# A change to a kernel

A Trainium2 kernel in raw Bass. Each change is traced through the code before it is run; then its result is given, and at the end why.

## The inputs

From the reference program:

~~~python
D_MODEL = 1024
BATCH = 1
SEQ = 256
DEPTH = 2
HEAD_DIM = 64
HGRN_WIDTH = D_MODEL // 4
HGRN_HEADS = HGRN_WIDTH // HEAD_DIM
HGRN_KEY_DIM = HEAD_DIM
HGRN_VAL_DIM = HEAD_DIM
HGRN_KEY_WIDTH = HGRN_HEADS * HGRN_KEY_DIM
HGRN_CHUNK = 64
ATTN_WIDTH = 3 * D_MODEL // 8
ATTN_HEADS = ATTN_WIDTH // HEAD_DIM
DILATED_PAIRS = ((128, 1), (512, 4), (2048, 16))
ATTN_BLOCK = 128
NUM_BUCKETS = 32
MAX_DISTANCE = 2048
SSM_WIDTH = D_MODEL - HGRN_WIDTH - ATTN_WIDTH
SSM_HEADS = SSM_WIDTH // HEAD_DIM
SSM_GROUPS = 2
SSM_STATE = 128
SSM_CONV = 4
SSM_CHUNK = 64
SSM_CONV_CH = SSM_WIDTH + 2 * SSM_GROUPS * SSM_STATE
MIX_WIDTH = HGRN_WIDTH + ATTN_WIDTH + SSM_WIDTH
IN_SIZES = (HGRN_KEY_WIDTH, HGRN_KEY_WIDTH, HGRN_WIDTH, HGRN_WIDTH, ATTN_WIDTH, ATTN_WIDTH, ATTN_WIDTH, SSM_WIDTH, SSM_CONV_CH, SSM_HEADS)
IN_COLS = 2 * HGRN_KEY_WIDTH + 2 * HGRN_WIDTH + 3 * ATTN_WIDTH + SSM_WIDTH + SSM_CONV_CH + SSM_HEADS
PEER_HEADS = 8
PEER_NKEYS = 128
PEER_DKEY = 128
def setup_inputs(seed=0):
    out = dict(first_inputs(seed))
    for name, value in second_inputs(seed + 1).items():
        if name != "x":
            out[name + "_2"] = value
    return out
def setup_inputs(seed=0):
    import zlib
    import numpy as np
    out = dict(_drawn_inputs(seed))
    spreads = {}
    factors = {'hgrn_norm_w': 6.446,
     'q_norm_w': 8.0,
     'k_norm_w': 8.0,
     'rel_bias': 3.554,
     'ssm_d': 5.503,
     'ssm_norm_w': 3.073,
     'ffn_norm_w': 8.0,
     'peer_w_query': 2.682,
     'peer_sub_keys': 2.692,
     'peer_down': 2.978,
     'peer_up': 2.681,
     'norm_mix_2': 4.598,
     'norm_ffn_2': 2.954,
     'norm_final_2': 8.21,
     'rg_conv_b_2': 3.059,
     'rg_b_a_2': 29.031,
     'rg_b_x_2': 22.028,
     'nsa_b_gate_2': 64.0,
     'nsa_pe_k_2': 64.0,
     'nsa_pe_v_2': 64.0}
    for name, (base, spread) in spreads.items():
        noise = np.random.default_rng([zlib.crc32(name.encode()), seed]).standard_normal(out[name].shape)
        drawn = base * np.exp(spread * noise) if base else spread * noise
        out[name] = jnp.asarray(drawn.astype(out[name].dtype))
    for name, factor in factors.items():
        out[name] = (out[name] * factor).astype(out[name].dtype)
    return out
~~~

## The kernel

This version passes the check below. Parts that the changes do not touch are left out, as marked.

~~~python
from contextlib import ExitStack
import numpy as np
import concourse.bass as bass
from concourse import mybir
F32 = mybir.dt.float32
U32 = mybir.dt.uint32
U8 = mybir.dt.uint8
ALU = mybir.AluOpType
ACT = mybir.ActivationFunctionType
AX = mybir.AxisListType
P = 128
T = 256
TT = T // P
D = 1024
KD = D // P
DEPTH = 2
HD = 64
SLOT = KD * 512
SLOTS = 3
EPS = 1e-6
U_I, U_G, U_Q, U_K, U_V, U_Z = 0, 256, 512, 896, 1280, 1664
IN_ORDER = (0, 5, 6, 1, 2, 3, 4)
AH = 6
SH = 6
SG = 2
PH = 8
TOPK = 16
NKEYS = 128
HYBRID_BLOCKS = 11
NSA_BLOCKS = 9
RG_BLOCKS_N = 7
STEPS_MLP = 32
RING = 4
NEG = -1.0e30
NUM_BUCKETS = 32
MAX_DISTANCE = 2048
NH = 16
NG = 4
NC = 15
ROWS = 64 * 3 + 384 + 6
COLS = 8 + 8 + 28 + 7 + 1
DT_TOK = 160
GT0, GT1 = 192, 160
HALF = NKEYS // 2
GROUPS = DT_TOK // 8
TILES0, TILES1 = 64, 32
TILES = TILES0 + TILES1
GBUF = 4
GATE_AT = tuple(1 + 3 * n for n in range(GROUPS))
TILES_HEAD = 4
TILES_AT = [2, 1, 2, 1, 2] * (GROUPS // 5) + [2, 2, 1, 2, 2] * (GROUPS // 5)
PAIRS = NKEYS
class Chain:
    def __init__(self, eng, sem):
        self.eng, self.sem, self.n = eng, sem, 0
    def add(self, ins):
        self.n += 1
        ins.then_inc(self.sem, 1)
    def sync(self):
        self.eng.wait_ge(self.sem, self.n)
    def link(self, ins):
        self.add(ins)
        self.sync()
def program(nc, I, out):
    ctx = ExitStack()
    with ctx:
        def sb(n, s, d=F32):
            return ctx.enter_context(nc.sbuf_tensor(n, s, d))
        ring = sb("weight_ring", [P, SLOTS * SLOT])
        X = sb("residual", [P, TT, D])
        HT = sb("hidden_T", [P, KD, T])
        arena = sb("arena", [P, 32768])
        ident = sb("identity", [P, P])
        hmask = sb("level_masks", [P, 8, P], U8)
        causal = sb("causal_T", [P, P])
# ... lines 76 to 90 left out
        bank = [ctx.enter_context(nc.psum_tensor(f"bank{i}", [P, 512], F32)) for i in range(8)]
        class Places:
            def __init__(self, at=0):
                self.at = at
            def __call__(self, *dims):
                n = int(np.prod(dims))
                v = arena[:, self.at:self.at + n]
                self.at += n
                assert self.at <= 32768, self.at
                if len(dims) == 1:
                    return v
                names = "abcde"[:len(dims)]
                return v.rearrange(f"p ({' '.join(names)}) -> p {' '.join(names)}",
                                   **{c: s for c, s in zip(names[1:], dims[1:])})
        at = Places()
        QC = at(512)
        U = at(TT, 2048)
        XC = at(7, T)
        DT = at(T)
        MIX = at(TT, D)
        TOEP = at(AH, T)
        QK, SQ = at(TT, 12, HD), at(TT, 12, HD)
        QKT = at(6, T)
        PR = at(AH, 384)
        PT = at(AH, 3, P)
        SHARED_AT = at.at
        GE, LC, reset, BC = at(512), at(512), at(512), at(512)
        EX_AT = at.at
        EX = at(8, 512)
        KEY_AT = at.at
        KEY = at(512)
        QL, KL = at(2, 512), at(2, 512)
        AD_AT = at.at
        AD = at(TT, 4, P)
        AX01 = at(4, P)
        OH, OS, GS = at(TT, 4, HD), at(TT, 4, HD), at(TT, 4, HD)
        sel = at(SH, P)
        at2 = Places(SHARED_AT)
        ones, dtv, cum, tmp1, tmp2, tmp3, tmp4 = (at2(T) for _ in range(7))
        assert at2.at <= EX_AT
        at2 = Places(EX_AT)
        XV, XA = at2(7, T), at2(7, T)
        assert at2.at <= KEY_AT
        at2 = Places(EX_AT)
        YS, YQ = at2(TT, 384), at2(TT, 384)
        assert at2.at <= EX_AT + 7 * T
        at2 = Places(KEY_AT)
        XS, XD = at2(TT, SH, HD), at2(TT, SH, HD)
        GT = at2(SG, 384)
        assert at2.at <= AD_AT
        at2 = Places(AD_AT)
        DEC = at2(SH, 384)
        ZS = U[:, :, U_Z:U_Z + 384]
        score_bank = lambda h: bank[(6, 7, 4, 5)[h % 4]]
        at4 = Places()
        XN = at4(TT, D)
        JUNK = at4(TT, D)
        HACT = arena[:, 0:NKEYS * DT_TOK].rearrange("p (n t) -> p n t", t=DT_TOK)
        OT = arena[:, 0:KD * DT_TOK].rearrange("p (k t) -> p k t", t=DT_TOK)
        at4 = Places(HALF * DT_TOK)
        CAND = at4(TT, PH, 256)
        V16, I16, I16F = at4(TT, 16, 16), at4(TT, 16, 16), at4(TT, 16, 16)
        TS, POS, PA, PB = at4(TT, PH, 16), at4(TT, PH, 16), at4(TT, PH, 16), at4(TT, PH, 16)
        N1, N2 = at4(TT, PH, 16), at4(TT, PH, 16)
        PAF, PBF = at4(TT, PH, 16), at4(TT, PH, 16)
        assert at4.at <= NKEYS * DT_TOK
        at4 = Places(NKEYS * DT_TOK)
        PAIR = at4(GBUF, 2 * D)
        ACC, GX = at4(2, D), at4(2, D)
        at4 = Places(NKEYS * DT_TOK)
        S1 = at4(TT, 16, NKEYS)
        QT = at4(PH, T)
        EQ = Places(NKEYS * DT_TOK)(TT, PH, 16, 16)
        at5 = Places(2 * TT * D)
        YG, XB, XR, RG_R, RG_I, RG_T, RG_V, RG_A = (at5(KD, T) for _ in range(8))
        rcol = at5(80)
        rt = at5(8, 8)
        at6 = Places(2 * TT * D)
        Q8 = at6(KD, T)
        ZC = at6(4, T)
        KS = at6(2, NG, T)
        VS = at6(2, TT, 256)
        GATE = at6(TT, 48)
        GV = at6(NH, 6)
        SB = at6(2, 800)
        PTN = at6(2, 1024)
        OA = at6(TT, D)
        dcon = at6(414)
        valid = at6(TT)
        pe_T = at6(2, 32)
        W2 = at6(2, HD)
        HID = at6(2, 2, 30)
        CBIAS = at6(4)
        KC = at6(60)
        VC = at6(4, HD)
        ncol = at6(16)
        nrow = at6(48 + D)
        scratch = ring[:, 2 * SLOT:3 * SLOT]
        IT = scratch[:, 0:3 * DT_TOK].rearrange("p (w t) -> p w t", t=DT_TOK)
        OH1 = scratch[:, 576:576 + 2048].rearrange("p (s t n) -> p s t n", s=2, n=P)
        OH2 = scratch[:, 2624:2624 + 1024].rearrange("p (s t n) -> p s t n", s=2, n=HALF)
        act_g = scratch[:, 768:1280].rearrange("p (s n) -> p s n", n=T)
        act_c = scratch[:, 1280:2304].rearrange("p (s n) -> p s n", n=T)
        SST = stat[:, 0:24]
        HST = stat[:, 160:184]
        YST = stat[:, 184:196]
        names = (
            "block_loaded0 block_loaded1 block_loaded2 params_loaded sel_loaded "
            "norm_squares norm_mean norm_root norm_scaled norm_turned norm_hidden "
            "proj_done proj_out_act proj_out_dve "
            "gate_exp forget_ready log_forget hgrn_taken ssm_taken mix_part level_exponent level_decay level_qk level_scores level_kept "
            "hgrn_product hgrn_mean hgrn_root hgrn_silu "
            "toeplitz_loaded qk_mean qk_root qk_normed qk_turned qk_T att_scores att_negmax att_probs att_turned "
            "att_PT att_product "
            "conv_done xbc_act dt_bent dt_exp a_exp cum_done small_turned small_T group_scores group_kept "
            "xs_turned xs_ready cum_rows decay_exponent decay_ready decayed_scores ssm_product z_silu ssm_mean ssm_root "
            "mix_turned mix_T out_added "
            "key_scores scores_copied gate_bent gate_exp_ready choice_ready choice_turned choice_T "
            "onehots_ready gates_product zeros_ready hidden_kept gated routing_done pack_ready "
            "pair_dot pair_act pair_weight pair_added pair_rows down_done down_copied back_turned "
            "step_loaded0 step_loaded1 step_loaded2 step_loaded3 step_used hidden_ready hidden_act hidden_gated "
            "stream_added stage_done act_chain dve_chain pe_chain "
            "rg_gates rg_gate_act rg_half rg_tanh rg_root_in rg_root rg_state "
            "cmp_hidden cmp_bias cmp_biased cmp_act cmp_out cmp_copied nsa_scores nsa_biased nsa_negmax nsa_probs nsa_scaled "
            "nsa_turned nsa_PT nsa_product nsa_copied nsa_gates nsa_loaded final_out"
        ).split()
        S = {n: ctx.enter_context(nc.semaphore(n)) for n in names}
        const_loaded = ctx.enter_context(nc.semaphore("const_loaded"))
        bias_product = ctx.enter_context(nc.semaphore("bias_product"))
        masks_ready = ctx.enter_context(nc.semaphore("masks_ready"))
        bounds_exp = ctx.enter_context(nc.semaphore("bounds_exp"))
        bounds_done = ctx.enter_context(nc.semaphore("bounds_done"))
        bias_ready = ctx.enter_context(nc.semaphore("bias_ready"))
        bias_stored = ctx.enter_context(nc.semaphore("bias_stored"))
        section_done = ctx.enter_context(nc.semaphore("section_done"))
        section_open = ctx.enter_context(nc.semaphore("section_open"))
        section_passed = ctx.enter_context(nc.semaphore("section_passed"))
        pack_moved = ctx.enter_context(nc.semaphore("pack_moved"))
        pair_loaded = [ctx.enter_context(nc.semaphore(f"pair_loaded{i}")) for i in range(GBUF)]
        out_stored = ctx.enter_context(nc.semaphore("out_stored"))
        toep_dram = nc.dram_tensor("distance_bias_scratch", (AH, 384), F32, kind="Internal").ap()
        block = ctx.enter_context(nc.Block())
        def section_end(eng, n):
            eng.drain().then_inc(section_done, 1)
            eng.wait_ge(section_open, n + 1)
            eng.sem_inc(section_passed, 1)
        class Stages:
            def __init__(self, eng):
                self.eng, self.n = eng, 0
            def end(self):
                self.n += 1
                self.eng.drain().then_inc(S["stage_done"], 1)
                self.eng.wait_ge(S["stage_done"], 3 * self.n)
                self.eng.drain()
        @block.sync
        def _(sp):
            def dense(blocks, load):
                for b in range(blocks):
                    if b >= SLOTS:
                        sp.wait_ge(S["proj_done"], 2 * (b - SLOTS + 1))
                    s = b % SLOTS
                    sp.dma_start(ring[:, s * SLOT:(s + 1) * SLOT], load(b)).then_inc(S[f"block_loaded{s}"], 16)
            def stream(blocks, steps, load):
                sp.wait_ge(S["proj_done"], 2 * blocks)
                for r in range(RING):
                    sp.dma_start(ring[:, r * 2048:(r + 1) * 2048], load(r)).then_inc(S[f"step_loaded{r}"], 16)
                with sp.Fori(1, steps // RING) as it:
                    for r in range(RING):
                        sp.wait_ge(S["step_used"], it * RING + (r - RING + 1))
                        sp.dma_start(ring[:, r * 2048:(r + 1) * 2048], load(it * RING + r)).then_inc(
                            S[f"step_loaded{r}"], 16)
            def peer(blocks, load):
                for i in range(PAIRS):
                    r = i % RING
                    if i < RING:
                        sp.wait_ge(S["proj_done"], 2 * blocks - 2 + i // 2 * 2)
                    elif i < PAIRS // 2 + RING:
                        sp.wait_ge(S["hidden_ready"], 2 * (i - RING + 1))
                    else:
                        sp.wait_ge(S["step_used"], i - RING + 1 - PAIRS // 2)
                    sp.dma_start(ring[:, r * 2048:(r + 1) * 2048], load(i)).then_inc(S[f"step_loaded{r}"], 16)
            def section_clear(n):
                sp.wait_ge(section_done, n * 4 + 4)
                sp.sem_inc(section_passed, 1)
                for name in names:
                    sp.sem_clear(S[name])
                sp.drain().then_inc(section_open, 1)
            for dst, name in ((ident, "c_ident"), (arena[:, 30300:31324].rearrange("p (l t) -> p l t", t=P), "c_masks"), (causal, "c_causal"), (anti, "c_anti"),
                              (iota, "c_iota"), (lball, "lower_bounds_in")):
                sp.dma_start(dst[:], I[name]).then_inc(const_loaded, 16)
            sp.dma_start(X[:], I["x"].rearrange("b (t p) d -> p (b t) d", p=P)).then_inc(const_loaded, 16)
            sp.dma_start(arena[0:NUM_BUCKETS + 1, 31600:31600 + AH], I["rel_bias_aug"]).then_inc(const_loaded, 16)
            sp.dma_start(arena[0:NUM_BUCKETS + 1, 31700:31700 + 384], I["c_bucket"]).then_inc(const_loaded, 16)
            sp.wait_ge(bias_ready, 1)
            sp.dma_start(toep_dram, arena[0:AH, 32200:32200 + 384]).then_inc(bias_stored, 16)
            sp.wait_ge(bias_stored, 16)
            for l in range(DEPTH):
                dense(HYBRID_BLOCKS, lambda b: I["dense_h"][l, b])
                peer(HYBRID_BLOCKS, lambda i: I["experts"][l, i])
                section_clear(l)
            dense(RG_BLOCKS_N, lambda b: I["dense_rg"][b])
            stream(RG_BLOCKS_N, STEPS_MLP, lambda i: I["mlp"][0, i])
            section_clear(DEPTH)
            dense(NSA_BLOCKS, lambda b: I["dense_nsa"][b])
            stream(NSA_BLOCKS, STEPS_MLP, lambda i: I["mlp"][1, i])
            sp.wait_ge(S["final_out"], TT)
            sp.dma_start(out["y"].rearrange("b (t p) d -> p (b t) d", p=P), XN).then_inc(out_stored, 16)
            sp.wait_ge(out_stored, 16)
        @block.tensor
        def _(pe):
            mm = nc.tensor.matmul
            stages = Stages(pe)
            def turn(o, i, n=P):
                return nc.tensor.transpose(o, i, ident[0:n, 0:n])
            def norm(count):
                for tt in range(TT):
                    pe.wait_ge(S["norm_scaled"], count * TT + tt + 1)
                    for kq in range(2):
                        for k in range(4):
                            last = turn(bank[tt * 2 + kq][:, k * P:(k + 1) * P],
                                        XN[:, tt, (kq * 4 + k) * P:(kq * 4 + k + 1) * P])
                        last.then_inc(S["norm_turned"], 1)
            def turn_rows(src, turned):
                for tt in range(TT):
                    for kq in range(2):
                        for k in range(4):
                            last = turn(bank[tt * 2 + kq][:, k * P:(k + 1) * P],
                                        src[:, tt, (kq * 4 + k) * P:(kq * 4 + k + 1) * P])
                        last.then_inc(turned, 1)
            def blk(b):
                s = b % SLOTS
                pe.wait_ge(S[f"block_loaded{s}"], 16 * (b // SLOTS + 1))
                if b >= 2:
                    pe.wait_ge(S["proj_out_act"], b - 1)
                    pe.wait_ge(S["proj_out_dve"], b - 1)
                return ring[:, s * SLOT:(s + 1) * SLOT].rearrange("p (k n) -> p k n", k=KD)
            def rows(b, src, n=512, between={}):
                w = blk(b)
                for tt in range(TT):
                    for k in range(KD):
                        last = mm(bank[4 + 2 * (b % 2) + tt][:, 0:n], src[:, k, tt * P:(tt + 1) * P], w[:, k, 0:n],
                                  start=k == 0, stop=k == KD - 1)
                        if k < KD - 1 and (tt, k) in between:
                            between[tt, k]()
                    last.then_inc(S["proj_done"], 1)
            def columns(b, tiles=4, small=0, between={}):
                w = blk(b)
                for j in range(tiles + bool(small)):
                    m = P if j < tiles else small
                    for k in range(KD):
                        last = mm(bank[4 + 2 * (b % 2) + j // 2][0:m, (j % 2) * T:(j % 2 + 1) * T],
                                  w[:, k, j * P:j * P + m], HT[:, k, :], start=k == 0, stop=k == KD - 1)
                        if k < KD - 1 and (j, k) in between:
                            between[j, k]()
                    if j % 2:
                        last.then_inc(S["proj_done"], 1)
            def stream(steps):
                outs = [bank[4 + o] for o in range(4)]
                def up(i, r):
                    pe.wait_ge(S[f"step_loaded{r}"], i * (16 // RING) + 16 if isinstance(i, int) else i * 4 + 16)
                    for k in range(KD):
                        last = mm(bank[r % 2][:, 0:T], ring[:, r * 2048 + k * P:r * 2048 + (k + 1) * P], HT[:, k, :],
                                  start=k == 0, stop=k == KD - 1)
                    last.then_inc(S["hidden_ready"], 1)
                def down(i, r):
                    pe.wait_ge(S["hidden_gated"], i + (r + 1))
                    for o in range(4):
                        last = mm(outs[o][:], act_c[:, r, (o // 2) * P:(o // 2 + 1) * P],
                                  ring[:, r * 2048 + 1024 + (o % 2) * 512:r * 2048 + 1024 + (o % 2 + 1) * 512],
                                  start=False, stop=False)
                    last.then_inc(S["step_used"], 1)
                pe.wait_ge(S["zeros_ready"], 1)
                for o in range(4):
                    mm(outs[o][:], zrow[:, 0:P], zrow[:], start=True, stop=False)
                up(0, 0)
                up(0, 1)
                with pe.Fori(0, steps // RING - 1) as it:
                    for r in range(RING):
                        down(it * RING, r)
                        up(it * RING + (RING if r + 2 >= RING else 0), (r + 2) % RING)
                i = steps - RING
                for r in range(RING):
                    down(i, r)
                    if r + 2 < RING:
                        up(i, r + 2)
                for o in range(4):
                    last = mm(outs[o][:], zrow[:, 0:P], zrow[:], start=False, stop=True)
                last.then_inc(S["step_used"], 1)
            pe.wait_ge(const_loaded, 16 * 9)
            mm(bank[0][0:AH, 0:384], arena[0:NUM_BUCKETS + 1, 31600:31600 + AH], arena[0:NUM_BUCKETS + 1, 31700:31700 + 384],
               start=True, stop=True).then_inc(bias_product, 1)
            def hybrid():
                norm(0)
                def level(lv):
                    pe.wait_ge(S["level_qk"], lv + 1)
                    if lv == 0:
                        pe.wait_ge(S["proj_out_act"], 1)
                    if lv >= 2:
                        pe.wait_ge(S["level_kept"], lv - 1)
                    for tt in range(TT if lv < 8 else 1):
                        for h in range(4):
                            r, c = 64 * (h % 2), (h // 2) * T
                            q = (QC if lv == 0 else QL[:, lv % 2, :])[r:r + 64, :]
                            kk = (KEY if lv == 0 else KL[:, lv % 2, :])[r:r + 64, :]
                            ts = tt * P if lv < 8 else P
                            o = (tt * 2 + h // 2) * P
                            last = mm(bank[2 * (lv % 2) + h % 2][:, o:o + P],
                                      kk[:, c + tt * P:c + (tt + 1) * P], q[:, c + ts:c + ts + P],
                                      start=True, stop=True)
                    last.then_inc(S["level_scores"], 1)
                def hgrn_product():
                    pe.wait_ge(S["level_kept"], 9)
                    pe.wait_ge(S["proj_out_act"], 4)
                    pe.wait_ge(S["proj_out_dve"], 4)
                    for tt in range(TT):
                        for h in range(4):
                            o = bank[3][:, tt * T + h * HD:tt * T + (h + 1) * HD]
                            if tt:
                                mm(o, AX01[:, h, :], U[:, 0, U_I + h * HD:U_I + (h + 1) * HD], start=True, stop=False)
                            last = mm(o, AD[:, tt, h, :], U[:, tt, U_I + h * HD:U_I + (h + 1) * HD],
                                      start=tt == 0, stop=True)
                    last.then_inc(S["hgrn_product"], 1)
                def ssm_groups():
                    pe.wait_ge(S["xbc_act"], 1)
                    for tt in range(TT):
                        for j in range(3):
                            last = turn(bank[tt][:, j * P:(j + 1) * P], XA[:, j, tt * P:(tt + 1) * P])
                    last.then_inc(S["xs_turned"], 1)
                    group(0)
                def group(g):
                    for tt in range(TT):
                        last = mm(bank[2 + g][:, tt * T:T + tt * P], XA[:, 3 + g, tt * P:(tt + 1) * P],
                                  XA[:, 5 + g, tt * P:T], start=True, stop=True)
                    return last
                def ssm_small():
                    pe.wait_ge(S["cum_done"], 1)
                    for w, src in enumerate((dtv, cum)):
                        for tt in range(TT):
                            o = 384 + (w * 2 + tt) * 8
                            last = turn(bank[2][:, o:o + SH], src[0:SH, tt * P:(tt + 1) * P], SH)
                    last.then_inc(S["small_turned"], 1)
                    pe.wait_ge(S["hgrn_taken"], 1)
                    group(1).then_inc(S["group_scores"], 1)
                def ssm_rows():
                    pe.wait_ge(S["xs_ready"], 2)
                    pe.wait_ge(S["sel_loaded"], 16)
                    for h in range(SH):
                        last = mm(bank[(0, 1, 3)[h // 2]][:, (h % 2) * T:(h % 2 + 1) * T], sel[0:SH, h, :], cum[0:SH, :],
                                  start=True, stop=True)
                    last.then_inc(S["cum_rows"], 1)
                def ssm_product():
                    pe.wait_ge(S["decayed_scores"], SG)
                    for h in range(SH):
                        mm(bank[2][:, h * HD:(h + 1) * HD], DEC[:, h, 0:P], XD[:, 0, h, :], start=True, stop=True)
                        mm(bank[3][:, h * HD:(h + 1) * HD], DEC[:, h, P:T], XD[:, 0, h, :], start=True, stop=False)
                        last = mm(bank[3][:, h * HD:(h + 1) * HD], DEC[:, h, T:384], XD[:, 1, h, :], start=False, stop=True)
                    last.then_inc(S["ssm_product"], 1)
                def qk_turn():
                    pe.wait_ge(S["qk_normed"], 1)
                    pe.wait_ge(S["proj_out_act"], 6)
                    pe.wait_ge(S["proj_out_dve"], 6)
                    for j in range(6):
                        for tt in range(TT):
                            o = bank[6 + tt][:, j * P:(j + 1) * P] if j < 4 else bank[0][:, (2 * tt + j - 4) * P:(2 * tt + j - 3) * P]
                            last = turn(o, QK[:, tt, 2 * j:2 * j + 2, :].rearrange("p a b -> p (a b)"))
                    last.then_inc(S["qk_turned"], 1)
                def att_scores(h):
                    if h == 0:
                        pe.wait_ge(S["qk_T"], 4)
                        pe.wait_ge(S["toeplitz_loaded"], 16)
                    if h == 2:
                        pe.wait_ge(S["proj_out_act"], 7)
                        pe.wait_ge(S["proj_out_dve"], 7)
                    if h >= 4:
                        pe.wait_ge(S["att_probs"], 2 * (h - 4) + 2)
                    r = 64 * (h % 2)
                    for tt in range(TT):
                        o = score_bank(h)[:, tt * P:tt * P + (tt + 1) * P]
                        mm(o, QKT[r:r + 64, h // 2, tt * P:(tt + 1) * P], QKT[r:r + 64, 3 + h // 2, 0:(tt + 1) * P],
                           start=True, stop=False)
                        last = mm(o, anti[:], TOEP[:, h, P - tt * P:T], start=False, stop=True)
                    last.then_inc(S["att_scores"], 1)
                def att_turn(h):
                    pe.wait_ge(S["att_probs"], 2 * h + 2)
                    if h >= 2:
                        pe.wait_ge(S["att_PT"], h - 1)
                    for j in range(3):
                        last = turn(bank[h % 2][:, j * P:(j + 1) * P], PR[:, h, j * P:(j + 1) * P])
                    last.then_inc(S["att_turned"], 1)
                def att_values(h):
                    if h == 0:
                        pe.wait_ge(S["ssm_taken"], 2)
                    pe.wait_ge(S["att_PT"], h + 1)
                    v = [U[:, tt, U_V + h * HD:U_V + (h + 1) * HD] for tt in range(TT)]
                    mm(bank[2][:, h * HD:(h + 1) * HD], PT[:, h, 0, :], v[0], start=True, stop=True)
                    mm(bank[3][:, h * HD:(h + 1) * HD], PT[:, h, 1, :], v[0], start=True, stop=False)
                    last = mm(bank[3][:, h * HD:(h + 1) * HD], PT[:, h, 2, :], v[1], start=False, stop=True)
                    if h == AH - 1:
                        last.then_inc(S["att_product"], 1)
                pe.wait_ge(S["norm_hidden"], 4)
                columns(0)
                columns(1, between={(2, 6): lambda: level(0)})
                columns(2, tiles=3, small=SH, between={(1, 3): lambda: level(1), (2, 0): lambda: level(2), (2, 3): lambda: level(3),
                                                       (2, 6): lambda: level(4), (3, 2): lambda: level(5), (3, 5): lambda: level(6)})
                rows(3, HT, between={(0, 0): lambda: level(7), (0, 3): lambda: level(8)})
                rows(4, HT, between={(0, 1): hgrn_product, (0, 4): ssm_groups, (1, 6): ssm_small})
                rows(5, HT, between={(0, 4): ssm_rows})
                rows(6, HT, between={(0, 2): ssm_product, (1, 2): qk_turn})
                for h in range(4):
                    att_scores(h)
                att_turn(0)
                att_scores(4)
                att_turn(1)
                att_values(0)
                att_scores(5)
                for h in range(2, AH):
# ... lines 507 to 521 left out
                for tt in range(TT):
                    for h in range(PH):
                        for c in range(2):
                            last = mm(bank[tt * 4 + h // 4 * 2 + c][:, (h % 4) * P:(h % 4 + 1) * P],
                                      QT[64 * c:64 * c + 64, h, tt * P:(tt + 1) * P], subk[64 * c:64 * c + 64, :],
                                      start=True, stop=True)
                            if h % 4 == 3:
                                last.then_inc(S["key_scores"], 1)
                pe.wait_ge(S["hidden_kept"], 2)
                for k in range(KD):
                    for rep in range(2):
                        mm(bank[4 + k // 4][64 * rep:64 * rep + 64, (k % 4) * P:(k % 4 + 1) * P], HT[:, k, GT0:T], ident[:],
                           start=True, stop=True)
                    for rep in range(4):
                        last = mm(bank[6 + k // 4][32 * rep:32 * rep + 32, (k % 4) * P:(k % 4 + 1) * P], HT[:, k, GT1:GT0], ident[:],
                                  start=True, stop=True)
                last.then_inc(S["pair_rows"], 1)
                peer()
            def peer():
                gate_bank = lambda n: bank[(2, 3, 4)[n % 3] if n < GROUPS else (2, 3, 0)[n % 3]]
                def hidden(s):
                    i = s // 2
                    pe.wait_ge(S[f"step_loaded{i % RING}"], 16 * (i // RING + 1))
                    pe.wait_ge(S["hidden_kept"], s + 1)
                    w = ring[:, (i % RING) * 2048 + (s % 2) * 1024:(i % RING) * 2048 + (s % 2 + 1) * 1024]
                    for k in range(KD):
                        last = mm(bank[s % 2][:, 0:DT_TOK], w[:, k * P:(k + 1) * P], HT[:, k, 0:DT_TOK],
                                  start=k == 0, stop=k == KD - 1)
                    last.then_inc(S["hidden_ready"], 1)
                def gates(n):
                    pe.wait_ge(S["onehots_ready"], n + 1)
                    if n >= 3:
                        pe.wait_ge(S["gated"], n - 2)
                    if n >= GROUPS:
                        pe.wait_ge(S["hidden_kept"], NKEYS + 2)
                    for j in range(8):
                        last = mm(gate_bank(n)[:, j * HALF:(j + 1) * HALF], OH1[:, n % 2, j, :], OH2[:, n % 2, j, :],
                                  start=True, stop=True)
                    last.then_inc(S["gates_product"], 1)
                def back(s):
                    i = NKEYS // 2 + s // 2
                    pe.wait_ge(S[f"step_loaded{i % RING}"], 16 * (i // RING + 1))
                    w = ring[:, (i % RING) * 2048 + (s % 2) * 1024:(i % RING) * 2048 + (s % 2 + 1) * 1024]
                    for k in range(KD):
                        last = mm(bank[4 + k // 2][:, (k % 2) * DT_TOK:(k % 2 + 1) * DT_TOK], w[:, k * P:(k + 1) * P], HACT[:, s, :],
                                  start=s == 0 and k % 2 == 0, stop=s == NKEYS - 1, skip_group_check=True)
                    if s % 2:
                        last.then_inc(S["step_used"], 1)
                    return last
# ... lines 571 to 603 left out
                for q in range(2):
                    mm(bank[2 + q][GT0 - P:P, :], fold[:, 0:64], ACC[:, 0, q * 512:(q + 1) * 512], start=True, stop=True)
                    last = mm(bank[2 + q][GT1 - P:GT0 - P, :], fold[:, 64:96], ACC[:, 1, q * 512:(q + 1) * 512], start=True, stop=True)
                last.then_inc(S["back_turned"], 1)
            for l in range(DEPTH):
# ... lines 609 to 678 left out
            for half in range(2):
                mm(bank[4][64 * half:64 * half + 64, 0:60], W2[0:64, 0, :], HID[0:64, 0, :, :].rearrange("p a b -> p (a b)"),
                   start=True, stop=True)
            for x in range(4):
                last = mm(bank[5][0:NC, x * HD:(x + 1) * HD], HID[0:64, 1, x // 2, (x % 2) * NC:(x % 2 + 1) * NC], W2[0:64, 1, :],
                          start=True, stop=True)
            last.then_inc(S["cmp_out"], 1)
            pe.wait_ge(S["cmp_copied"], 1)
            def nsa_scores(h):
# ... lines 688 to 691 left out
                for br in range(2):
                    o = bank[(2 * h + br) % 4]
                    for tt in range(TT):
                        q = Q8[p0:p0 + 64, h // 2, tt * P:(tt + 1) * P]
                        last = mm(o[:, tt * P:tt * P + (tt + 1) * P], q, KS[p0:p0 + 64, br, g, 0:(tt + 1) * P], start=True, stop=True)
                        if br:
                            last = mm(o[:, 384 + NC * tt:384 + NC * (tt + 1)], q, KC[p0:p0 + 64, x * NC:(x + 1) * NC], start=True, stop=True)
                    last.then_inc(S["nsa_scores"], 1)
            def nsa_turn(h):
                pe.wait_ge(S["nsa_scaled"], h + 1)
                if h:
                    pe.wait_ge(S["nsa_PT"], h)
                s = SB[:, h % 2, :]
                for br in range(2):
                    for j in range(3):
                        turn(bank[4 + br][:, j * P:(j + 1) * P], s[:, br * 384 + j * P:br * 384 + (j + 1) * P])
                    last = turn(bank[4 + br][0:NC, 384:512], s[:, 768 + NC * br:768 + NC * (br + 1)])
                last.then_inc(S["nsa_turned"], 1)
            def nsa_values(h):
# ... lines 711 to 715 left out
                for tt in range(TT):
                    o = bank[6 + g % 2][:, tt * 256 + (h % 4) * HD:tt * 256 + (h % 4 + 1) * HD]
                    for br in range(2):
                        for j in range(tt + 1):
                            mm(o, PTN[:, h % 2, br * 512 + (tt + j) * P:br * 512 + (tt + j + 1) * P],
                               VS[:, br, j, g * HD:(g + 1) * HD], start=br + j == 0, stop=False)
                    last = mm(o, PTN[0:NC, h % 2, tt * 512 + 384:tt * 512 + 512], VC[0:NC, x, :], start=False, stop=True)
                last.then_inc(S["nsa_product"], 1)
            nsa_scores(0)
# ... lines 725 to 760 left out
        def _(act):
            A = nc.scalar.activation
            stages = Stages(act)
            chain = Chain(act, S["act_chain"])
            def norm(count):
                for tt in range(TT):
                    A(JUNK[:, tt, :], X[:, tt, :], ACT.Square, accum_out=SST[:, tt:tt + 1]).then_inc(S["norm_squares"], 1)
                act.wait_ge(S["norm_mean"], count + 1)
                A(SST[:, 4:6], SST[:, 2:4], ACT.Sqrt).then_inc(S["norm_root"], 1)
            def out_half(b, dst, half=0, **kw):
                act.wait_ge(S["proj_done"], 2 * b + 1 + half)
                A(dst, bank[4 + 2 * (b % 2) + half][:, 0:dst.free_size()], ACT.Copy, **kw).then_inc(S["proj_out_act"], 1)
# ... lines 773 to 775 left out
            def params(l):
                act.dma_start(pcol[:], I["cols_h"][l]).then_inc(S["params_loaded"], 16)
                act.dma_start(prow[:], I["rows_h"][l].partition_broadcast(P)).then_inc(S["params_loaded"], 16)
                act.dma_start(pdt[:, 0:2], I["dts_h"][l]).then_inc(S["params_loaded"], 16)
                act.dma_start(subk[:], I["subk_h"][l]).then_inc(S["params_loaded"], 16)
# ... lines 781 to 821 left out
                def probs(h):
                    act.wait_ge(S["att_negmax"], h + 1)
                    for tt in range(TT):
                        A(PR[:, h, tt * P:tt * P + (tt + 1) * P], score_bank(h)[:, tt * P:tt * P + (tt + 1) * P], ACT.Exp,
                          bias=stat[:, 80 + 2 * h + tt:81 + 2 * h + tt],
                          accum_out=stat[:, 96 + 2 * h + tt:97 + 2 * h + tt]).then_inc(S["att_probs"], 1)
                def turned_probs(h):
                    act.wait_ge(S["att_turned"], h + 1)
                    A(PT[:, h, :, :].rearrange("p a b -> p (a b)"), bank[h % 2][:, 0:384], ACT.Copy).then_inc(
                        S["att_PT"], 1)
# ... lines 832 to 863 left out
                def hidden(s):
                    act.wait_ge(S["hidden_ready"], s + 1)
                    A(HACT[:, s, :], bank[s % 2][:, 0:DT_TOK], ACT.Gelu_apprx_tanh).then_inc(S["hidden_kept"], 1)
                def pair(j):
                    act.wait_ge(S["pair_dot"], j + 1)
                    u = j % 6
                    A(cpair[:, u:u + 1], adot[:, u:u + 1], ACT.Gelu_apprx_tanh).then_inc(S["pair_act"], 1)
                    act.wait_ge(S["pair_act"], j + 1)
                    A(cpair[:, u:u + 1], cpair[:, u:u + 1], ACT.Copy, scale=picked[:, 1, j:j + 1]).then_inc(S["pair_weight"], 1)
# ... lines 873 to 901 left out
            def stream_act(steps, func):
                with act.Fori(0, steps // RING) as it:
                    for r in range(RING):
                        act.wait_ge(S["hidden_ready"], it * RING + (r + 1))
                        A(act_g[:, r % 2, :], bank[r % 2][:, 0:T], func).then_inc(S["hidden_act"], 1)
# ... lines 907 to 966 left out
            def nsa_PT(h):
                act.wait_ge(S["nsa_turned"], h + 1)
                if h >= 2:
                    act.wait_ge(S["nsa_product"], h - 1)
                for br in range(2):
                    A(PTN[:, h % 2, br * 512:br * 512 + 384], bank[4 + br][:, 0:384], ACT.Copy)
                    last = A(PTN[0:NC, h % 2, br * 512 + 384:br * 512 + 512], bank[4 + br][0:NC, 384:512], ACT.Copy)
                last.then_inc(S["nsa_PT"], 1)
# ... lines 975 to 992 left out
        def _(dve):
            V = nc.vector
# ... lines 995 to 997 left out
            def bc(ap, shape):
                return ap.broadcast_to(shape)
            def norm(count, weights):
                dve.wait_ge(S["norm_squares"], 2 * count + 2)
                V.tensor_scalar(SST[:, 2:4], SST[:, 0:2], 1.0 / D, EPS, ALU.mult, ALU.add).then_inc(S["norm_mean"], 1)
                dve.wait_ge(S["norm_root"], count + 1)
                link(V.reciprocal(SST[:, 6:8], SST[:, 4:6]))
                for tt in range(TT):
                    V.tensor_scalar(XN[:, tt, :], X[:, tt, :], SST[:, 6 + tt:7 + tt], None, ALU.mult).then_inc(
                        S["norm_scaled"], 1)
                turned_out(S["norm_turned"], S["norm_hidden"], 4 * count, weights)
            def turned_out(turned, done, base, weights=None):
                for n in range(4):
                    tt, kq = n // 2, n % 2
                    dve.wait_ge(turned, base + n + 1)
                    dst = HT[:, kq * 4:kq * 4 + 4, tt * P:(tt + 1) * P]
                    src = bank[n][:].rearrange("p (k t) -> p k t", k=4)
                    if weights is None:
                        V.tensor_copy(dst, src).then_inc(done, 1)
                    else:
                        V.tensor_tensor(dst, src, bc(weights[:, kq * 4:kq * 4 + 4].unsqueeze(2), [P, 4, P]),
                                        ALU.mult).then_inc(done, 1)
            def out_half(b, dst):
                dve.wait_ge(S["proj_done"], 2 * b + 2)
                V.tensor_copy(dst, bank[5 + 2 * (b % 2)][:, 0:dst.free_size()]).then_inc(S["proj_out_dve"], 1)
            def log1p_exp(x, e, r, z, z2, p, done):
                link(V.tensor_scalar(r, e, 2.0, None, ALU.add))
                link(V.reciprocal(r, r))
                link(V.tensor_tensor(z, e, r, ALU.mult))
                link(V.tensor_tensor(z2, z, z, ALU.mult))
                link(V.tensor_scalar(p, z2, 1.0 / 15, None, ALU.mult))
                for n in (13, 11, 9, 7, 5, 3):
                    link(V.scalar_tensor_tensor(p, p, 1.0 / n, z2, ALU.add, ALU.mult))
                link(V.tensor_scalar(p, p, 1.0, 2.0, ALU.add, ALU.mult))
                link(V.tensor_tensor(p, p, z, ALU.mult))
                link(V.scalar_tensor_tensor(done, x, 0.0, p, ALU.max, ALU.add))
# ... lines 1034 to 1045 left out
            V.memset(lball[:, 0, :], 0.0).then_inc(bounds_done, 1)
            V.tensor_tensor(fold[:, 0:64], ident[:, 0:64], ident[:, 64:P], ALU.add).then_inc(bounds_done, 1)
            dve.wait_ge(bounds_done, 7)
            V.tensor_tensor(fold[:, 64:96], fold[:, 0:32], fold[:, 32:64], ALU.add).then_inc(bounds_done, 1)
# ... lines 1050 to 1229 left out
                def negmax(h):
                    dve.wait_ge(S["att_scores"], h + 1)
                    add(V.reduce_max(stat[:, 2 * h:2 * h + 1], score_bank(h)[:, 0:P], AX.X))
                    add(V.reduce_max(stat[:, 2 * h + 1:2 * h + 2], score_bank(h)[:, P:384], AX.X))
                    sync()
                    V.tensor_scalar(stat[:, 80 + 2 * h:82 + 2 * h], stat[:, 2 * h:2 * h + 2], -1.0, None, ALU.mult).then_inc(
                        S["att_negmax"], 1)
# ... lines 1237 to 1345 left out
                def onehots(n):
                    g, half = n % GROUPS, n // GROUPS
                    if n >= 2:
                        dve.wait_ge(S["gates_product"], n - 1)
                    it = IT[:, :, 8 * g:8 * g + 8].unsqueeze(3)
                    V.tensor_tensor(OH1[:, n % 2, :, :], bc(iota[:].unsqueeze(1), [P, 8, P]), bc(it[:, 0], [P, 8, P]), ALU.is_equal)
                    e = OH2[:, n % 2, :, :]
                    link(V.tensor_tensor(e, bc(iota[:, half * HALF:(half + 1) * HALF].unsqueeze(1), [P, 8, HALF]),
                                         bc(it[:, 1], [P, 8, HALF]), ALU.is_equal))
                    V.tensor_tensor(e, e, bc(it[:, 2], [P, 8, HALF]), ALU.mult).then_inc(S["onehots_ready"], 1)
                def keep(n):
                    g, half = n % GROUPS, n // GROUPS
                    dve.wait_ge(S["gates_product"], n + 1)
                    dve.wait_ge(S["hidden_kept"], 2 + HALF * (half + 1))
                    h = HACT[:, half * HALF:(half + 1) * HALF, 8 * g:8 * g + 8]
                    V.tensor_tensor(h, h, gate_bank(n)[:].rearrange("p (t n) -> p n t", t=8), ALU.mult).then_inc(S["gated"], 1)
                def dot(j):
                    n = len(range(j % GBUF, TILES, GBUF)) * l
                    dve.wait_ge(pair_loaded[j % GBUF], 16 * (n + j // GBUF + 1))
                    rows = PAIR[:, j % GBUF, 0:D]
                    V.tensor_tensor_reduce(out=rows, in0=rows, in1=GX[:, j // TILES0, :], scale=1.0, scalar=0.0, op0=ALU.mult, op1=ALU.add,
                                           accum_out=adot[:, j % 6:j % 6 + 1]).then_inc(S["pair_dot"], 1)
                def weigh(j):
                    dve.wait_ge(S["pair_weight"], j + 1)
                    rows, c = PAIR[:, j % GBUF, D:2 * D], cpair[:, j % 6:j % 6 + 1]
                    acc = ACC[:, j // TILES0, :]
                    if j % TILES0 == 0:
                        V.tensor_scalar(acc, rows, c, None, ALU.mult).then_inc(S["pair_added"], 1)
                    else:
                        dve.wait_ge(S["pair_added"], j)
                        V.scalar_tensor_tensor(acc, rows, c, acc, ALU.mult, ALU.add).then_inc(S["pair_added"], 1)
                dve.wait_ge(S["pair_rows"], 5)
                j = 0
                def tiles(count):
                    nonlocal j
                    for _ in range(count):
                        dot(j)
                        if j:
                            weigh(j - 1)
                        j += 1
# ... lines 1386 to 1405 left out
            def add_rows(first):
                n = 0
                for b in (first, first + 1):
                    for tt in range(TT):
                        dve.wait_ge(S["proj_done"], 2 * b + 1 + tt)
                        c0 = (b - first) * 512
                        n += 1
                        V.tensor_tensor(X[:, tt, c0:c0 + 512], X[:, tt, c0:c0 + 512], bank[4 + 2 * (b % 2) + tt][:],
                                        ALU.add).then_inc(S["out_added"], 1)
                    dve.wait_ge(S["out_added"], n)
                    dve.sem_inc(S["proj_out_dve"], 1)
            def stream_dve(steps, gated):
                with dve.Fori(0, steps // RING) as it:
                    for r in range(RING):
                        dve.wait_ge(S["hidden_act"], it * RING + (r + 1))
                        g = act_g[:, r % 2, :]
                        V.tensor_tensor(act_c[:, r, :], g, WT[:, bass.ds(it * RING + r, 1), :].rearrange("p a b -> p (a b)") if gated else g,
                                        ALU.mult).then_inc(S["hidden_gated"], 1)
                dve.wait_ge(S["step_used"], steps + 1)
                for o in range(4):
                    tt, c0 = o // 2, (o % 2) * 512
                    V.tensor_tensor(X[:, tt, c0:c0 + 512], X[:, tt, c0:c0 + 512], bank[4 + o][:], ALU.add).then_inc(
                        S["stream_added"], 1)
# ... lines 1429 to 1534 left out
            def nsa_scale(h):
                s = SB[:, h % 2, :]
                dve.wait_ge(S["nsa_probs"], h + 1)
                r = stat[:, 80 + 8 * (h % 2):86 + 8 * (h % 2)]
                link(V.reciprocal(r, stat[:, 64 + 8 * (h % 2):70 + 8 * (h % 2)]))
                link(V.tensor_tensor(r, r, GV[:, h, :], ALU.mult))
                by = s[:, 0:768].rearrange("p (b n) -> p b n", b=2)
                rv = r[:, 0:4].rearrange("p (b t) -> p b t", t=2)
                add(V.tensor_tensor(by[:, :, 0:128], by[:, :, 0:128], bc(rv[:, :, 0:1], [P, 2, 128]), ALU.mult))
                add(V.tensor_tensor(by[:, :, 128:384], by[:, :, 128:384], bc(rv[:, :, 1:2], [P, 2, 256]), ALU.mult))
                c = s[:, 768:798].rearrange("p (t n) -> p t n", t=2)
                V.tensor_tensor(c, c, bc(r[:, 4:6].unsqueeze(2), [P, 2, NC]), ALU.mult).then_inc(S["nsa_scaled"], 1)
            def nsa_copy(g):
                dve.wait_ge(S["nsa_product"], 4 * g + 4)
                V.tensor_copy(OA[:, :, g * 256:(g + 1) * 256], bank[6 + g % 2][:].rearrange("p (t n) -> p t n", t=2)).then_inc(
                    S["nsa_copied"], 1)
# ... lines 1551 to 1570 left out
def t5_bucket(dist):
    exact = NUM_BUCKETS // 2
    d = np.maximum(dist, 1).astype(np.float32)
    large = exact + (np.log(d / exact) / np.log(MAX_DISTANCE / exact) * (NUM_BUCKETS - exact)).astype(np.int32)
    return np.where(dist < exact, dist, np.minimum(large, NUM_BUCKETS - 1)).astype(np.int32)
def constants():
# ... lines 1577 to 1579 left out
    c["c_iota"] = np.tile(np.arange(P, dtype=np.float32), (P, 1))
# ... lines 1581 to 1606 left out
def blocks_of(w, n=512):
    rows, cols = w.shape
    pad = -cols % n
    if pad:
        w = np.concatenate([w, np.zeros((rows, pad), w.dtype)], 1)
    v = w.reshape(KD, P, (cols + pad) // n, n).transpose(2, 1, 0, 3)
    return v.reshape(-1, P, KD * n)
def by_column(v):
    return v.reshape(-1, P).T
# ... lines 1616 to 1651 left out
def kernel(**inputs):
    from concourse import bacc
    from concourse.bass_utils import run_bass_kernel_spmd
    arrays = layouts({k: np.asarray(v) for k, v in inputs.items()})
    nc = bacc.Bacc("TRN2", target_bir_lowering=False, num_devices=1)
    ins = {n: nc.dram_tensor("in_" + n, a.shape, mybir.dt.from_np(a.dtype), kind="ExternalInput").ap() for n, a in arrays.items()}
    y = nc.dram_tensor("y_out", (1, T, D), F32, kind="ExternalOutput").ap()
    program(nc, ins, {"y": y})
    r = run_bass_kernel_spmd(nc, [{"in_" + n: a for n, a in arrays.items()}], core_ids=[0])
    return r.results[0]["y_out"]
~~~

## The check

Each version is built for the chip and then run in the instruction-level simulator with its race detector on. The run must end, and the outputs must be finite and agree with the reference within bounds. A version can fail by a data race, a semaphore race, a deadlock, NaN or inf, wrong values, a read of memory that it has not written, or a refusal by the build. The simulator fills memory that was never written with NaN and refuses most reads of bytes that still belong to an earlier tile.

## Change 1, to the kernel above

~~~diff
--- before.py
+++ after.py
@@ -303,6 +303,8 @@
             def turn(o, i, n=P):
                 return nc.tensor.transpose(o, i, ident[0:n, 0:n])
             def norm(count):
+                for _ in range(16):
+                    mm(bank[0][:, 0:P], ident[:], ident[:], start=True, stop=True)
                 for tt in range(TT):
                     pe.wait_ge(S["norm_scaled"], count * TT + tt + 1)
                     for kq in range(2):
~~~

### Trace

1. The diff has one hunk, in the tensor-queue `norm(count)`. Sixteen `mm(bank[0][:, 0:P], ident[:], ident[:], start=True, stop=True)` are placed ahead of the loop that opens with `pe.wait_ge(S["norm_scaled"], ...)`. They touch `ident` (read), PSUM bank 0, columns 0 to 127, all 128 partitions (write), and no semaphore.

2. Are the operands legal? `ident` is fp32 [128,128] in SBUF, used as both stationary and moving operand. The output is 128 fp32 columns, 512 bytes, inside one 2 KiB bank. Each matmul is its own group with start and stop set, so nothing accumulates, and the result is the finite identity. Legality closes here.

3. Is `ident` written before the first read? `sp.dma_start(dst[:], I[name]).then_inc(const_loaded, 16)` loads it, one of six in that loop, followed by X, the bias table and the bucket table: nine increments, 144. The tensor queue executes `pe.wait_ge(const_loaded, 16 * 9)` before `hybrid` can be called. Only the full 144 passes, so all nine have landed. No NaN arises from this read.

4. What was bank 0 doing just before the first call? On the same queue, after that wait: `mm(bank[0][0:AH, 0:384], ...)` with `.then_inc(bias_product, 1)`. It puts the distance bias in partitions 0 to 5, columns 0 to 383. A consumer must move that to SBUF, because `sp.dma_start(toep_dram, arena[0:AH, 32200:32200 + 384])` ships it after `sp.wait_ge(bias_ready, 1)`, and the Trainium skill's PSUM page states that DMA cannot touch PSUM. So some Vector or Scalar instruction reads bank 0 after `bias_product` reaches 1. That instruction is in lines left out, but the increment on `bias_product` and the later wait on `bias_ready` imply it.

5. Question: does anything hold the new matmuls until that read is done? The printed code shows `hybrid()` starting with `norm(0)`, and `norm(0)` now starts with the 16 matmuls. Previously the first bank 0 write in `norm` came after `pe.wait_ge(S["norm_scaled"], 1)`. That increment comes from the Vector queue's `norm`, which is reached after the setup work, so it could stand between the bias read and the turn. The new writes are above this wait. Lines 609 to 678, which hold the body of the layer loop, are left out; no printed tensor-queue line waits on `bias_ready` or any reader's semaphore.

6. The first trip by hand: tensor queue issues the bias matmul, `bias_product` becomes 1 on its completion, and the next instruction is matmul 1 of 16 into `bank[0][:, 0:128]`. Its rows 0 to 5, columns 0 to 127 are bias bytes. The reader starts only after `bias_product` is 1, while the sixteen writes run without a wait. Reader and writers overlap in bytes, and in bank and quadrant 0. The PSUM page says a TensorE write against a Vector or Scalar read of one bank and quadrant is a collision, and asks for a semaphore guard by bank. None is seen here. The suspicion stands.

7. Does matmul order help? Matmuls complete in program order, so bias product and new writes do not race each other. This orders writer against writer only, not the reader.

8. Second layer: before its `norm(0)`, `section_end` drains and waits `section_open`, which SP raises after `section_done` reaches 4 per section. Earlier bank 0 readers have drained, if the left-out loop calls it as its SP counterpart `section_clear(l)` suggests.

9. Later norms in a section: in `hybrid`, rows preceding a norm likely read the turned mix, so bank 0 to 3 copies would come before them through waits on the turned result. Those lines are left out and are not needed for the finding. Within one `norm`, the matmuls precede the turns into bank 0 on the same queue, and the turns overwrite columns 0 to 127 with start semantics, so the identity does not leak into `HT`.

10. Weighing: the unguarded write of bank 0 over the bias, in the first `norm(0)`, is met first. Wrong bias values may also follow, but unordered accesses are there on every schedule. No hang is seen, since no semaphore count changes. The forecast is a data race on bank 0 between the added matmuls and the bias read.

Verdict before the run: it fails with a data race (chance of passing: 8 in 100).

### Result

The version failed with a data race.

~~~text
PsumBankConflict: PSUM bank conflict (core 0): DVE READ(bank0) and the earlier PE WRITE(bank0) both use PSUM bank 0, partitions 0-31, and nothing orders them: the earlier instruction is PE instruction #13 and engine DVE is only synchronized with PE instructions through #1.
Prior Instruction I-1147 :  PE Matmult out=[dt.float32@bank0_set:[[512, 128], [1, 128]]] in=[dt.float32@identity_set:[[128, 128], [1, 128]], dt.float32@identity_set:[[128, 128], [1, 128]]] start_tensor_calc=True stop_tensor_calc=True tile_size=(128, 128) tile_position=(0, 0) 
Current Instruction I-12757 : DVE TensorCopy wait:S[bias_product]>=1 out=[dt.float32@arena_set+32200:[[32768, 6], [1, 384]]] in=[dt.float32@bank0_set:[[512, 6], [1, 384]]]  update:S[bias_ready]++1
~~~

## Trying a fix

Step 6 found this: PE instruction #13, an added `ident` matmul, writes bank 0 while the DVE TensorCopy, 6 partitions by 384 columns, waits only for `bias_product`>=1. Its completion raises `bias_ready`, so the tensor queue must wait for that once, before `norm(0)`.

~~~diff
--- before.py
+++ after.py
@@ -382,4 +382,5 @@
             mm(bank[0][0:AH, 0:384], arena[0:NUM_BUCKETS + 1, 31600:31600 + AH], arena[0:NUM_BUCKETS + 1, 31700:31700 + 384],
                start=True, stop=True).then_inc(bias_product, 1)
+            pe.wait_ge(bias_ready, 1)
             def hybrid():
                 norm(0)
~~~

The TensorCopy raises `bias_ready` on completion, so every added matmul now follows its read. `bias_ready` is outside `names` and never cleared there, and its count is unchanged. The copy needs only `bias_product` from the tensor queue, so a cycle is unlikely. The remaining risk is a later `norm(1)` whose bank 0 readers are ordered by left-out waits; the output projection before it likely depends on those readers. Chance of passing: 85 in 100.

The patched version passed the check.

The run confirms that the wait orders the added matmuls behind the bias copy and that the later norms pass; the patched version was not run on a chip. The patch cures the fault and keeps all sixteen matmuls of each call. "must wait for that once, before `norm(0)`" is too strong: the wait could also stand inside `norm`, above them. The forecast's view of `norm(1)` rested on left-out lines.

## Why change 1 failed

A semaphore orders only what its increment follows: `bias_product` tells the Vector queue that the bias is there, but tells the tensor queue nothing about the read. Before the change the first bank 0 write of `norm` stood behind `norm_scaled`, which the Vector queue raises, likely after the copy in its program.

A run on a chip could go wrong too: the PSUM page states that a TensorE write with a VectorE read on one bank and quadrant at the same time raises `PSUM_COLLISION` and that colliding reads mostly get wrong data, and a write landing before the read would replace bias values.

The trace in hindsight. The forecast was right, and steps 4 to 6 decided it; they hold. Step 4 inferred the reader from left-out lines, and the message confirms it as a Vector instruction. Steps 8 and 9 rested on left-out lines for the later norms; the patched version keeps bank 0 there with no further wait and passes, so the check found no conflict at those calls.

To carry over. When matmuls are added ahead of a wait, look for the last use of their PSUM bank on each other engine and for the wait that orders that use before the new write; a wait further down no longer covers it.
